# A change to a kernel

A Trainium2 kernel in raw Bass. Each change is traced through the code before it is run; then its result is given, and at the end why.

## The inputs

From the reference program:

~~~python
D_MODEL = 1024
BATCH = 1
SEQ = 512
DEPTH = 1
HEAD_DIM = 64
SB_HEADS = 8
SB_WIDTH = SB_HEADS * HEAD_DIM
RW_HEADS = 8
RW_WIDTH = RW_HEADS * HEAD_DIM
DECAY_LORA = 64
ICLR_LORA = 64
GATE_LORA = 160
N_BRANCHES = 2
SHIFT_WIDTH = 3 * RW_WIDTH + DECAY_LORA + ICLR_LORA + GATE_LORA
IN_COLS = 3 * SB_WIDTH + SHIFT_WIDTH + N_BRANCHES * D_MODEL
N_GROUPS = 4
EXPERTS_PER_GROUP = 8
N_EXPERTS = N_GROUPS * EXPERTS_PER_GROUP
TOP_K_IN_GROUP = 2
D_EXPERT = 512
Q_BLOCK = 128
NORM_EPS = 1e-6
GN_EPS = 64e-5
L2_EPS = 1e-12
kernel_name = 'hybrid_stickbreak_rwkv7_hmoe_block'
_drawn_inputs = setup_inputs
def setup_inputs(seed: int = 0) -> dict:
    key = jax.random.key(seed)
    ks = jax.random.split(key, 32)
    f32 = jnp.float32
    L = DEPTH
    def nrm(k, shape, scale):
        return jax.random.normal(k, shape, f32) * scale
    return {
        'x': nrm(ks[0], (BATCH, SEQ, D_MODEL), 1.0),
        'c': nrm(ks[1], (BATCH, D_MODEL), 1.0),
        'w_mod': nrm(ks[2], (L, D_MODEL, 6 * D_MODEL), 0.5 * D_MODEL ** -0.5),
        'b_mod': nrm(ks[3], (L, 6 * D_MODEL), 0.01),
        'norm_gains': 1.0 + nrm(ks[4], (L, 4, D_MODEL), 0.02),
        'w_in': nrm(ks[5], (L, D_MODEL, IN_COLS), D_MODEL ** -0.5),
        'gate_bias': nrm(ks[6], (L, N_BRANCHES * D_MODEL), 0.01),
        'shift_mu': jax.random.uniform(ks[7], (L, SHIFT_WIDTH), f32),
        'w0': nrm(ks[8], (L, RW_WIDTH), 0.5),
        'w_decay_up': nrm(ks[9], (L, DECAY_LORA, RW_WIDTH), 0.5 * DECAY_LORA ** -0.5),
        'a0': nrm(ks[10], (L, RW_WIDTH), 0.1),
        'w_iclr_up': nrm(ks[11], (L, ICLR_LORA, RW_WIDTH), ICLR_LORA ** -0.5),
        'w_gate_up': nrm(ks[12], (L, GATE_LORA, RW_WIDTH), GATE_LORA ** -0.5),
        'k_k': 0.85 + nrm(ks[13], (L, RW_WIDTH), 0.05),
        'k_a': 1.0 + nrm(ks[14], (L, RW_WIDTH), 0.05),
        'r_k': nrm(ks[15], (L, RW_HEADS, HEAD_DIM), 0.1),
        'lnx_w': 1.0 + nrm(ks[16], (L, RW_WIDTH), 0.02),
        'lnx_b': nrm(ks[17], (L, RW_WIDTH), 0.01),
        'w_o_sb': nrm(ks[18], (L, SB_WIDTH, D_MODEL), SB_WIDTH ** -0.5),
        'w_o_rw': nrm(ks[19], (L, RW_WIDTH, D_MODEL), RW_WIDTH ** -0.5),
        'w_out': nrm(ks[20], (L, D_MODEL, D_MODEL), D_MODEL ** -0.5),
        'w_group': nrm(ks[21], (L, D_MODEL, N_GROUPS), D_MODEL ** -0.5),
        'w_router': nrm(ks[22], (L, D_MODEL, N_EXPERTS), D_MODEL ** -0.5),
        'w_up1': nrm(ks[23], (L, N_EXPERTS, D_MODEL, D_EXPERT), D_MODEL ** -0.5),
        'w_up3': nrm(ks[24], (L, N_EXPERTS, D_MODEL, D_EXPERT), D_MODEL ** -0.5),
        'w_down': nrm(ks[25], (L, N_EXPERTS, D_EXPERT, D_MODEL), D_EXPERT ** -0.5),
    }
def setup_inputs(seed=0):
    import zlib
    import numpy as np
    out = dict(_drawn_inputs(seed))
    spreads = {}
    factors = {'gate_bias': 7.372, 'k_k': 4.407, 'lnx_w': 3.122, 'lnx_b': 8.0}
    for name, (base, spread) in spreads.items():
        noise = np.random.default_rng([zlib.crc32(name.encode()), seed]).standard_normal(out[name].shape)
        drawn = base * np.exp(spread * noise) if base else spread * noise
        out[name] = __import__('jax').numpy.asarray(drawn.astype(out[name].dtype))
    for name, factor in factors.items():
        out[name] = (out[name] * factor).astype(out[name].dtype)
    return out
~~~

## The kernel

This version passes the check below. Parts that the changes do not touch are left out, as marked.

~~~python
from contextlib import ExitStack
import numpy as np
import concourse.bass as bass
from concourse import mybir
F32 = mybir.dt.float32
F32R = mybir.dt.float32r
I32 = mybir.dt.int32
ALU = mybir.AluOpType
ACT = mybir.ActivationFunctionType
AX = mybir.AxisListType.X
P = 128
T = 512
# ... lines 13 to 16 left out
FT = W // P
HD = 64
NH = 8
C = 64
NCH = T // C
# ... lines 22 to 24 left out
CAP = 64
# ... lines 26 to 91 left out
def build(nc, x, c, w_mod, b_mod, gains, w_in, gate_bias, shift_mu, w0, w_decay_up, a0, w_iclr_up, w_gate_up,
# ... lines 93 to 95 left out
    with ctx:
        def sb(name, shape, dt=F32):
# ... lines 98 to 105 left out
        with (nc.sbuf_tensor("results", [P, D], F32R) as yo, nc.sbuf_tensor("key_rows", [P, 2, T], F32) as key_rows,
# ... lines 107 to 136 left out
        with nc.sbuf_tensor("under_back", [P, 12 * 2048 + 512], F32), nc.sbuf_tensor("back", [P, NSET, T], F32R) as back:
# ... lines 138 to 152 left out
        idx_i = sb("idx_i", [P, MAXB], I32)
        idx_now = sb("idx_now", [P, NSET], I32)
        nblk_i = sb("nblk_i", [1, 24], I32)
        ps = ctx.enter_context(nc.psum_tensor("ps", [P, 8, 512], F32))
        psf = ps[:, :, :].rearrange("p b n -> p (b n)")
        def K(name):
            a, w = CONST[name]
            return cst[:, a:a + w]
# ... lines 161 to 167 left out
        eps_rms, eps_gn, one, nowhere = (K("eps")[:, i:i + 1] for i in range(4))
# ... lines 169 to 175 left out
        s_MT, s_X, s_XT, s_Mak, s_Mrb, s_Mrk, s_W = 10, 11, 12, 14, 3, 7, 6
        s_H, s_y, s_y2 = 6, 10, 12
# ... lines 178 to 182 left out
        tok = {i: arena[:, i, :].rearrange("p (c f d) -> p c f d", c=NCH, f=FT) for i in (s_Vt, s_Bt, s_Kt, s_H)}
        chk = {i: arena[:, i, :].rearrange("p (f c t) -> p f c t", f=FT, c=NCH)
               for i in (s_MT, s_X, s_XT, s_Mak, s_Mrb, s_Mrk, s_W, s_B, s_Kd)}
# ... lines 186 to 219 left out
        sil, hid, hidT = (S(13, 1)[:, 256 * i:256 * i + 256] for i in range(3))
        acc = x1
        x1_stored, x1_rows = ([S(i)[:, D * h:D * h + D] for i in (0, 1, 15, 16)] for h in range(2))
        route2 = ST[:, :, :].rearrange("p b n -> p (b n)")
# ... lines 224 to 229 stand in the diff
            return a.rearrange("p (j q k) -> p j q k", j=2, k=KD // 2)
        def in_row_order(a):
            return a.rearrange("p (j q k) -> p q j k", j=2, k=KD // 2)
        def row_order(a):
# ... lines 234 to 238 left out
        def up_pair(u, k):
# ... lines 240 to 242 left out
            first, step = ((8, 2), (0, 15))[u - 1]
            return arena[:, first + q:first + q + step + 1:step, o:o + 512]
# ... lines 245 to 279 left out
        gram_done, gram_evac, invw_done, invw_evac, invx_done, invx_evac, invt_done, invt_evac = (sem(n) for n in (
            "gram_done", "gram_evac", "invw_done", "invw_evac", "invx_done", "invx_evac", "invt_done", "invt_evac"))
        hp_done, hp_evac, zc_done, zc_evac, sa_done, sa_evac, st_done, st_evac, yc_done, yc_evac = (sem(n) for n in (
            "hp_done", "hp_evac", "zc_done", "zc_evac", "sa_done", "sa_evac", "st_done", "st_evac", "yc_done", "yc_evac"))
# ... lines 284 to 320 left out
        HP_BANK = (0, 1, 6, 7)
# ... lines 322 to 328 left out
        EARLY = (0, 2, 1, 3)
# ... lines 330 to 341 left out
        before = {}
# ... lines 343 to 368 left out
        def ring_place(n):
            if slot_of[n] >= 5:
                return S({5: 6, 6: 11}[slot_of[n]], 2)
            at = {3: 4096, 4: 4096 + 2048}.get(slot_of[n], 4096 * slot_of[n])
# ... lines 373 to 421 left out
        def _(sp):
            sp.wait_ge(params_in, 16 * N_SMALL)
            for n, (name, src, width, sl) in enumerate(chunk_table):
# ... lines 425 to 449 left out
                sp.dma_start(ring_place(n).rearrange("p (k n) -> p k n", k=src.shape[1]), src).then_inc(ring_in[sl], 16)
# ... lines 451 to 521 left out
        def _(pool):
# ... lines 523 to 564 left out
            def output_weight_lower(half, k):
                pool.wait_ge(w_rounded, W_ROUNDED + KD * half + k + 1)
                nc.gpsimd.tensor_tensor(wo_lo[half][k], chunk(("WO1", "WO0")[half], KD)[:, k, :], wo_hi[half][k].bitcast(F32), ALU.subtract).then_inc(w_split, 1)
# ... lines 568 to 610 left out
        def _(act):
            links = [0]
            def link(ins):
                links[0] += 1
                ins.then_inc(act_link, 1)
# ... lines 616 to 645 left out
            def weight_upper(n):
# ... lines 647 to 650 left out
                A(upper(n), chunk(name, KD)[:, ks, cols], ACT.Copy).then_inc(w_rounded, 1)
            weight_upper(0)
            weight_upper(1)
            for k in range(KD):
# ... lines 655 to 663 left out
                A(h_hi[:, k, :], h_first[:, k, :], ACT.Copy).then_inc(h_rounded, 1)
            g = 0
            def evac(dst, func, **kw):
                nonlocal g
                act.wait_ge(pa_done, g + 1)
                bank = ps[:, g % 6, 0:T]
                ins = A(dst, bank[0:dst.shape[0], :], func, **kw)
                ins.then_inc(pa_evac, 1)
# ... lines 672 to 687 left out
            for f in range(FT):
                evac(S4(s_g)[:, f, :], ACT.Copy)
# ... lines 690 to 697 left out
            for f in range(FT):
                weight_upper(N_RW + 4 + f)
                evac(S4(s_q)[:, f, :], ACT.Copy, scale=HD ** -0.5)
            for f in range(FT):
                weight_upper(N_RW + 8 + f)
                evac(S4(s_ka)[:, f, :], ACT.Copy)
            act.wait_ge(tok_src, 1)
            for t in range(NT):
                evac(S4(s_va)[:, t, :], ACT.Copy)
            for n in range(0, 3 * NCH, 2):
                act.wait_ge(tr_done, n + 1)
                cc, dst = n % NCH, tok[(s_Vt, s_Bt, s_Kt)[n // NCH]]
                src = ps[0:64, n % 6, :].rearrange("p (f d) -> p f d", f=FT)
                A(dst[0:64, cc, :, :], src[:, :, 0:64], ACT.Copy)
                A(dst[64:128, cc, :, :], src[:, :, 64:128], ACT.Copy).then_inc(tr_act, 1)
            act.wait_ge(lora_in, 16 * 5)
            A(tri_r[:, 0, :], K("ntri"), ACT.Copy)
            A(tri_r[:, 1, :], K("nones"), ACT.Copy).then_inc(lora_tri, 1)
# ... lines 716 to 724 left out
            def round_term(h):
                act.wait_ge(sp_masked, h + 1)
                A(sp_hi[h % 2], e_buf[h % 2], ACT.Copy).then_inc(sp_rounded, 1)
# ... lines 728 to 733 left out
            def values_out(p):
                act.wait_ge(av_all, 2 * p + 2)
                A(S4(s_q)[:, p, :], ps[:, 6, :], ACT.Copy).then_inc(ysb_ready, 1)
# ... lines 737 to 746 left out
                gate_out(2 * p + 1)
            values_out(NH // 2 - 1)
            eyeb = K("eye").rearrange("p (o t) -> p o t", o=1).broadcast_to((P, FT * NCH, C))
            for place in (s_X, s_W):
                A(S(place).rearrange("p (g t) -> p g t", t=C), eyeb, ACT.Copy).then_inc(eye_copied, 1)
            act.wait_ge(gs_evac, KD)
            A(merged[:, :, :], merged[:, :, :], ACT.Sigmoid).then_inc(gs_ready, 1)
            def by_parity(a):
                return a.rearrange("p (c h) t -> p h c t", h=2)
            def w_out_of_psum(n):
                act.wait_ge(invw_done, n + 1)
                if n >= FT:
# ... lines 759 to 766 stand in the diff
                A(turned(s_XT, HD), turned(s_W, 0), ACT.Copy)
                A(turned(s_XT, 0), turned(s_W, HD), ACT.Copy).then_inc(invt_swap, 1)
            def output_evac(n):
                act.wait_ge(mix_done, KD + n + 1)
                if n >= 2:
                    act.wait_ge(sb_gated, n - 1)
                A(osb[:, n % 2, :], ps[:, 2 + n % 2, :], ACT.Copy).then_inc(osb_evac, 1)
            swap_halves(0)
# ... lines 775 to 780 left out
            for n in range(5 * FT):
                w_out_of_psum(n)
                if n % FT == FT - 1:
                    output_evac(n // FT + 3)
                    if n // FT < 3:
                        at = slice(2 * (n // FT), 2 * (n // FT) + 2)
                        A(h_hi[:, at, :], hT[:, at, :], ACT.Copy)
            act.wait_ge(dve_chunk, 8)
            act.wait_ge(sb_gated, KD)
            A(h_kept[:, :, :], hT[:, 6:KD, :], ACT.Copy).then_inc(h_rounded, 1)
            def gate_upper(i):
# ... lines 792 to 794 left out
                    arrived(act, f"GR{n // 2}")
                if i % 2 == 0 and n >= 2:
                    act.wait_ge(mix_done, 2 * KD + n - 1)
                A(hi, whole_, ACT.Copy).then_inc(w_rounded, 1)
            gate_upper(0)
            gate_upper(1)
            for b in range(4):
                act.wait_ge(hp_done, 2 * (b // 2) + 2)
                for f0 in range(2):
                    first = 4 * (b // 2) + (b + f0) % 2
                    A(tok[s_H][:, first:first + 3:2, f0::2, :],
                      ps[:, HP_BANK[b], :].rearrange("p (c f d) -> p c f d", c=2, f=FT)[:, :, f0::2, :],
                      ACT.Copy).then_inc(hp_evac, 1)
            act.wait_ge(modc_turned, 1)
            A(shift_row, ps[:, 3, P:P + NG + E], ACT.Copy)
            link(A(prow[0:32, :], ps[0:32, 3, 0:P], ACT.Copy))
            act.dma_start(mod_dram.rearrange("m (f p) -> (m f) p", p=P), prow[0:32, :]).then_inc(rows_moved, 16)
            act.wait_ge(h_split[1], KD // 2 + 1)
            A(h_hi[:, 6:KD, :], hT[:, 6:KD, :], ACT.Copy).then_inc(h_rounded, 1)
            gate_upper(2)
            gate_upper(3)
# ... lines 816 to 818 left out
            for cc in range(NCH):
# ... lines 820 to 822 left out
                A(SAs[:, cc % 2, :].rearrange("p (g b v) -> p g b v", b=2, v=HD),
                  ps[:, 4:6, 256:384].rearrange("p b (g v) -> p g b v", v=HD), ACT.Copy).then_inc(sa_evac, 1)
                act.wait_ge(yc_done, cc + 1)
                for a in (0, HD):
                    A(S4(s_y)[a:a + HD, :, C * cc:C * cc + C],
                      ps[HD - a:2 * HD - a, 7 if cc % 2 else 0, 0:256].rearrange("p (f t) -> p f t", f=FT),
                      ACT.Copy).then_inc(yc_evac, 1)
# ... lines 830 to 844 left out
            for f in range(FT):
                act.wait_ge(yrw_ready, f + 1)
                A(y_hi[f], S4(s_y)[:, f, :], ACT.Copy).then_inc(h_rounded, 1)
# ... lines 848 to 850 left out
            def output_weight_upper(half, k):
                A(wo_hi[half][k], chunk(("WO1", "WO0")[half], KD)[:, k, :], ACT.Copy).then_inc(w_rounded, 1)
            arrived(act, "WO1")
            for k in range(KD):
                output_weight_upper(0, k)
                act.wait_ge(merged_ready, k + 1)
                A(m_hi[k], merged[:, k, :], ACT.Copy).then_inc(h_rounded, 1)
# ... lines 858 to 866 left out
            for t in range(NT):
# ... lines 868 to 873 left out
                if t == NT - 1:
                    act.wait_ge(x1T_done, NT + 1)
                    A(x1T[:, t % 2, 0:4, :], ps[:, 2, :].rearrange("p (k t) -> p k t", k=4), ACT.Copy).then_inc(x1T_evac, 1)
# ... lines 877 to 879 left out
                if t < NT - 1:
                    act.wait_ge(x1T_done, t + 1)
                    A(x1T[:, t % 2, :, :], psf[:, 1024 * (t % 2):1024 * (t % 2) + D].rearrange("p (k t) -> p k t", k=KD),
                      ACT.Copy).then_inc(x1T_evac, 1)
# ... lines 884 to 893 left out
            A(hrow[0], ps[:, 0, :], ACT.Copy).then_inc(rows_moved, 1)
            act.wait_ge(factor_ready, 2)
            act.wait_ge(hg_done, 1)
            for k in range(KD):
                at = P * (k % 4) + CAP * (k // 4)
                A(hgT[:, k, :], ps[:, 0, at:at + CAP], ACT.Identity, scale=V("A1", k), bias=V("SH1", k)).then_inc(hg_ready, 1)
# ... lines 900 to 923 left out
            for t in range(NT):
                if t < 2:
                    A(row_order(x1_rows[t]), in_row_order(x1_stored[t]), ACT.Copy, scale=std2[:, t:t + 1]).then_inc(x1_ready, 1)
# ... lines 927 to 933 left out
        def _(dve):
            links = [0]
            def link(ins):
                links[0] += 1
                ins.then_inc(dve_link, 1)
                dve.wait_ge(dve_link, links[0])
            TT, TS, STT, CP = (nc.vector.tensor_tensor, nc.vector.tensor_scalar, nc.vector.scalar_tensor_tensor,
# ... lines 941 to 948 left out
            def mod_rows_out(j):
                dve.wait_ge(mod_done, j + 1)
                row, half = EARLY[j] // 2, EARLY[j] % 2
                CP(acc_e[:, row, 512 * half:512 * half + 512], ps[:, 5 + j % 2, :]).then_inc(acc_ready, 1)
            def late_steps(j, ks):
# ... lines 954 to 956 left out
                for k in ks:
                    if k == 0:
                        ins = TS(acc, src[:, k, :], V("silc", 0), None, ALU.mult)
                    else:
                        ins = STT(acc, src[:, k, :], V("silc", k), acc, ALU.mult, ALU.add)
# ... lines 962 to 980 left out
            def modulation_columns(half):
                at = 4 * half
                dve.wait_ge(modcol_done, half + 1)
                TT(V("SH1", at, 4), ps[:, 7, at:at + 4], V("bmod", at, 4), ALU.add)
                link(TT(V("A1", at, 4), ps[:, 7, 8 + at:12 + at], V("bmod", 8 + at, 4), ALU.add))
                STT(V("A1", at, 4), V("A1", at, 4), 1.0, V("g0", at, 4), ALU.add, ALU.mult).then_inc(modcol_ready, 1)
            def odd_rows(half):
                dve.wait_ge(modcol_ready, half + 1)
# ... lines 989 to 1019 left out
            for f in range(FT):
                ins = TS(S4(s_kk)[:, f, :], S4(s_k)[:, f, :], V("kk", f), None, ALU.mult)
            link(ins)
            TT(S(s_kk2), S(s_kk), S(s_kk), ALU.mult).then_inc(kk2_ready, 1)
            for f in range(FT):
                dve.wait_ge(pa_evac, 15 + f + 1)
                for cc in range(NCH):
                    sl = slice(C * cc, C * cc + C)
                    ins = nc.vector.tensor_tensor_scan(S4(s_cum)[:, f, sl], K("ones")[:, 0:C], S4(s_sig)[:, f, sl], 0.0,
# ... lines 1029 to 1042 left out
            ARv = S(s_AR, 2).rearrange("p (g a t) -> p g a t", a=2, t=C)
            P3 = lambda i: S(i).rearrange("p (g t) -> p g t", t=C)
# ... lines 1045 to 1047 left out
            for f in range(FT):
                ins = TS(S4(s_a)[:, f, :], S4(s_a)[:, f, :], V("ka", f), V("omka", f), ALU.mult, ALU.add)
            link(ins)
            link(TT(S(s_k), S(s_k), S(s_a), ALU.mult))
            weight_lower(N_RW + 6)
            for f in range(FT):
                ins = STT(S4(s_a)[:, f, :], S4(s_r)[:, f, :], V("rk", f), S4(s_k)[:, f, :], ALU.mult, ALU.mult)
            ins.then_inc(bonus_in, 1)
            TT(ARv[:, :, 1, :], P3(s_r), P3(s_P), ALU.mult)
            weight_lower(N_RW + 7)
            link(CP(PC[:, :], P3(s_P)[:, :, C - 1]))
            link(TT(S(s_Kd), S(s_k), S(s_Pi), ALU.mult))
            pcb = PC[:, :].rearrange("p (g o) -> p g o", o=1).broadcast_to((P, FT * NCH, C))
# ... lines 1061 to 1069 left out
            for n in range(1, 3 * NCH, 2):
                dve.wait_ge(tr_done, n + 1)
                cc, dst = n % NCH, tok[(s_Vt, s_Bt, s_Kt)[n // NCH]]
# ... lines 1073 to 1087 left out
            own = eb[:, 0:2048].rearrange("p (j q n) -> p j q n", j=4, q=4)
            dve.wait_ge(av_all, NH)
            for j in range(NH):
                dve.wait_ge(lcol_done, j + 1)
                TT(own[:, j % 4], ps[:, LATE_BANK[j], :].rearrange("p (q n) -> p q n", q=4),
                   K("ident").rearrange("p (o n) -> p o n", o=1).broadcast_to((P, 4, P)), ALU.mult).then_inc(lcol_evac, 1)
                dve.wait_ge(lcol_evac, j + 1)
                ins = nc.vector.tensor_reduce(modc[:, 4 * j:4 * j + 4].rearrange("p (q o) -> p q o", o=1), own[:, j % 4], AX, ALU.add)
            dve.wait_ge(av_all, NH)
            eyeb = K("eye").rearrange("p (o t) -> p o t", o=1).broadcast_to((P, FT * NCH, C))
            link(CP(P3(s_XT), eyeb))
            dve.wait_ge(eye_copied, 2)
            def mk(name, k=0):
                return K(name)[:, 64 * k:64 * k + 64].rearrange("p (o t) -> p o t", o=1).broadcast_to((P, NCH, C))
            def late_columns():
                link(TT(modc, modc, V("bl", 0, 32), ALU.add))
                for m, (plus, gi) in enumerate(((0.0, 0), (0.0, None), (1.0, 1), (0.0, 2))):
                    if gi is not None:
                        ins = STT(V("modc", 8 * m, 8), V("modc", 8 * m, 8), plus, V("gl", 8 * gi, 8), ALU.add, ALU.mult)
                link(ins)
                by_col = lambda m: V("modc", 8 * m, 8).rearrange("p (k o) -> p k o", o=1).broadcast_to((P, KD, NG + E))
                dve.wait_ge(wr_in, 32)
                TT(shift_wr, wr[:, :, :], by_col(1), ALU.mult)
                TT(wr[:, :, :], wr[:, :, :], by_col(2), ALU.mult).then_inc(modc_ready, 1)
            for f in range(FT):
                BA = psf[:, 0:1024].rearrange("p (c a t) -> p c a t", c=NCH, a=2)
                KA = psf[:, 3072:4096].rearrange("p (c a t) -> p c a t", c=NCH, a=2)
                MM = ps[:, 4 + f % 2, :].rearrange("p (c t) -> p c t", c=NCH)
                dve.wait_ge(gram_done, 3 * f + 1)
                TT(chk[s_MT][:, f], BA[:, :, 0, :], mk("strictU"), ALU.mult)
                nc.vector.copy_predicated(chk[s_XT][:, f, f % 2::2], mk("lvlU")[:, 0:NCH // 2].bitcast(I32), BA[:, f % 2::2, 0, :])
                nc.vector.copy_predicated(chk[s_W][:, f, 1 - f % 2::2], mk("lvlU")[:, 0:NCH // 2].bitcast(I32),
                                          BA[:, 1 - f % 2::2, 0, :])
                dve.wait_ge(gram_done, 3 * f + 2)
                TT(chk[s_Mrb][:, f], BA[:, :, 1, :], mk("inclU"), ALU.mult).then_inc(gram_evac, 1)
                nc.vector.copy_predicated(chk[s_X][:, f], mk("lvlL").bitcast(I32), MM).then_inc(gram_evac, 1)
                dve.wait_ge(gram_done, 3 * f + 3)
                TT(chk[s_Mak][:, f], KA[:, :, 0, :], mk("strictU"), ALU.mult)
# ... lines 1126 to 1143 stand in the diff
                hi, lo, whole_ = gate_half(i)
                dve.wait_ge(w_rounded, N_UNITS + i + 1)
                TT(lo, whole_, hi.bitcast(F32), ALU.subtract).then_inc(w_split, 1)
            PCv = PC[:, :].rearrange("p (f c) -> p f c", c=NCH)
            f4 = lambda a: a.rearrange("p (f v) -> p f v", f=FT)
            pairs = lambda a: a.rearrange("p (g b v) -> p g b v", b=2, v=HD)
            for cc in range(NCH):
                if cc == 0:
                    dve.wait_ge(hp_evac, 8)
                    CP(Zs[:, :], tok[s_H][:, 0, :, :].rearrange("p f v -> p (f v)")).then_inc(zc_evac, 1)
                else:
                    dve.wait_ge(zc_done, cc)
                    dve.wait_ge(sa_done, cc)
                    TT(pairs(Zs), ps[:, 4:6, 0:128].rearrange("p b (g v) -> p g b v", v=HD),
                       tok[s_H][:, cc, :, :].rearrange("p (g b) v -> p g b v", b=2), ALU.add).then_inc(zc_evac, 1)
                if cc < NCH - 1:
                    if cc == 0:
                        dve.wait_ge(st_done, 1)
                        CP(ST[:, 1, :], ps[:, 6, 0:256]).then_inc(st_evac, 1)
                    else:
                        dve.wait_ge(st_evac, cc)
                        pc1 = PCv[:, :, cc:cc + 1].broadcast_to((P, FT, HD))
# ... lines 1166 to 1200 left out
            bc = lambda a, n: a.broadcast_to((P, a.shape[1], n))
            ident3 = K("ident").rearrange("p (o q) -> p o q", o=1)
            io = K("iota64").rearrange("p (o n) -> p o n", o=1)
# ... lines 1204 to 1211 left out
            def choose(t0):
                t1 = t0 + 2
                of = lambda a: a[:, t0:t1]
                def first_max(vals, n, mx, oh_, tmp, idx):
                    link(TT(of(tmp), of(vals), bc(of(mx), n), ALU.is_lt))
                    link(STT(of(tmp), of(tmp), 64.0, io[:, :, 0:n].broadcast_to((P, 2, n)), ALU.mult, ALU.add))
                    link(nc.vector.tensor_reduce(of(idx), of(tmp), AX, ALU.min))
                    link(TT(of(oh_), io[:, :, 0:n].broadcast_to((P, 2, n)), bc(of(idx), n), ALU.is_equal))
# ... lines 1220 to 1222 left out
                og = of(ohg).rearrange("p t (g o) -> p t g o", o=1).broadcast_to((P, 2, NG, EG))
# ... lines 1224 to 1266 left out
            TT(picked, picked, o1(of_first).broadcast_to((P, NT, CAP)), ALU.mult).then_inc(factor_ready, 1)
# ... lines 1268 to 1281 left out
            TT(tm12, oh12, base.rearrange("p (o e) -> p o e", o=1).broadcast_to((P, N2, E)), ALU.mult).then_inc(factor_ready, 1)
# ... lines 1283 to 1298 left out
            for i in range(N2):
                TS(ohb[:, i, :], K("iota64")[:, 0:MAXB], blk_[:, i:i + 1], K("dest")[:, i:i + 1], ALU.is_equal, ALU.mult).then_inc(factor_ready, 1)
# ... lines 1301 to 1304 left out
            def rows_turned_in(count):
                dve.wait_ge(hg_done, count)
                for k in range(KD):
                    at = P * (k % 4) + CAP * (k // 4)
# ... lines 1309 to 1332 left out
            CP(slot_key, K("slot")[:, 0:NSET]).then_inc(back_step, 1)
# ... lines 1334 to 1386 left out
            for i in range(N2):
                TS(ohw[:, i, :], K("iota64")[:, 0:MAXB], blk_[:, i:i + 1], routf[:, i:i + 1], ALU.is_equal, ALU.mult).then_inc(factor_ready, 1)
# ... lines 1389 to 1426 left out
        def _(pe):
# ... lines 1428 to 1439 left out
            def mod_columns(i):
                pe.wait_ge(acc_ready, i + 1)
                row, half = EARLY[i] // 2, EARLY[i] % 2
# ... lines 1443 to 1516 left out
            for f in range(FT):
# ... lines 1518 to 1521 left out
                mm(ps[:, 6 + f % 2, :], K("blk"), S4(s_kk2)[:, f, :], start=True, stop=True).then_inc(pd_done, 1)
            for n in range(N_RW + 1, len(proj_tiles)):
                project(n)
            def bonus_sums():
                pe.wait_ge(bonus_in, 1)
                for f in range(FT):
                    if f >= 2:
                        pe.wait_ge(bonus_ready, f - 1)
                    mm(ps[:, 6 + f % 2, :], K("blk"), S4(s_bonus)[:, f, :], start=True, stop=True).then_inc(pd_done, 1)
            banks = [group() for _ in range(NT)]
            for n in range(len(proj_tiles), N_UNITS):
                pe.wait_ge(w_split, n + 1)
                for kk in range(2):
                    k = 2 * (n - len(proj_tiles)) + kk
                    hi, lo = upper(n)[:, kk, :], lower(n)[:, kk, :]
                    for t in range(NT):
                        at, b = slice(P * t, P * t + P), banks[t]
# ... lines 1539 to 1578 left out
            def values(p):
                pe.wait_ge(gs_evac, 2 * p + 2)
                pe.wait_ge(att_masked, 2 * p + 2)
                for j in range(NT):
                    for a in (0, HD):
                        h = 2 * p + a // HD
                        last = mm(ps[a:a + HD, 6, P * j:T], S4(s_va)[:, j, HD * h:HD * h + HD],
                                  e_buf[h % 2][:, OFF[j]:OFF[j] + WID[j]], start=(j == 0), stop=(j == NT - 1),
                                  skip_group_check=True)
                last.then_inc(av_all, 2)
            def gate(branch, n, ks, bank):
# ... lines 1590 to 1597 left out
                if branch == "GR":
                    for k in ks:
# ... lines 1600 to 1605 left out
                        mm(ps[:, bank, :], hi[:, k % 4, :], h_hi[:, k, :], start=(k == 0), stop=False)
                        mm(ps[:, bank, :], hi[:, k % 4, :], h_lo_late[k], start=False, stop=False)
                        last = mm(ps[:, bank, :], lo[:, k % 4, :], h_hi[:, k, :], start=False, stop=(k == KD - 1))
# ... lines 1609 to 1612 left out
                for k in ks:
                    last = mm(ps[:, bank, :], w[:, k, P * (n % 2):P * (n % 2) + P], hT[:, k, :], start=(k == 0), stop=(k == KD - 1))
# ... lines 1615 to 1642 left out
            def late_sum(j):
# ... lines 1644 to 1646 left out
                mm(ps[:, LATE_BANK[j], :], K("ones"), acc_l[j], start=True, stop=True).then_inc(lcol_done, 1)
# ... lines 1648 to 1650 left out
            for f in range(FT):
                def products(src, o):
                    for cc in range(NCH):
                        for a in (0, HD):
                            last = mm(psf[a:a + HD, o + P * cc:o + P * cc + P], chk[src][a:a + HD, f, cc, :],
                                      AR[a:a + HD, f, cc, :, :].rearrange("p a t -> p (a t)"), start=True, stop=True,
                                      skip_group_check=True)
# ... lines 1658 to 1668 left out
                for cc in range(NCH):
                    for a in (0, HD):
                        last = mm(ps[a:a + HD, 4 + f % 2, C * cc:C * cc + C], AR[a:a + HD, f, cc, 0, :],
                                  chk[s_B][a:a + HD, f, cc, :], start=True, stop=True, skip_group_check=True)
                last.then_inc(gram_done, 1)
                if f >= 1:
                    pe.wait_ge(gram_evac, 3 * f)
                products(s_Kd, 3072)
            pe.wait_ge(gram_evac, 3 * FT)
            for n in range(len(GRAM_FILL), 3):
# ... lines 1679 to 1714 stand in the diff
                    w_product(n)
                    attention_output(n // FT + 3, (n % FT,))
                if n >= 1:
                    pe.wait_ge(invw_evac, n)
                    pe.wait_ge(invt_swap, FT)
                    if n - 1 >= FT:
                        pe.wait_ge(invt_evac, n - FT)
# ... lines 1722 to 1724 left out
            pe.wait_ge(invt_evac, 5 * FT)
            pe.wait_ge(osb_evac, KD)
            pe.wait_ge(modc_ready, 1)
            tr(ps[0:32, 3, 0:P], V("modc", 0, 32), ident)
            for k in range(KD):
                last = mm(ps[:, 3, P:P + NG + E], K("ones"), shift_wr[:, k, :], start=(k == 0), stop=(k == KD - 1),
                          skip_group_check=True)
            last.then_inc(modc_turned, 1)
            for cc in range(NCH):
                at = 256 * (cc % 4 // 2)
                for f in range(FT):
                    bank = HP_BANK[2 * (cc // 4) + (f + cc) % 2]
                    for a in (0, HD):
                        q = other_half(f, cc, a)
                        last = mm(ps[q:q + HD, bank, at + HD * f:at + HD * f + HD], chk[s_Mak][a:a + HD, f, cc, :],
                                  tok[s_Vt][a:a + HD, cc, f, :], start=True, stop=True, skip_group_check=True)
                if cc % 4 == 3:
                    last.then_inc(hp_done, 2)
            fa = [(f, a) for f2 in range(0, FT, 2) for a in (0, HD) for f in (f2, f2 + 1)]
            for cc in range(NCH):
                cur = ST[:, cc % 2, :]
                def gate_part(at):
                    n, k = divmod(GR_PART * cc + at, KD)
                    gate("GR", n, (k, k + 1), 2 + n % 2)
                gate_part(0)
                if cc:
                    pe.wait_ge(st_evac, cc)
                    for f, a in fa:
                        o = other_half(f, cc, a)
                        last = mm(ps[o:o + HD, 4 + f % 2, HD * (f // 2):HD * (f // 2) + HD], AR[a:a + HD, f, cc, 0, :],
                                  cur[a:a + HD, HD * f:HD * f + HD], start=True, stop=True, skip_group_check=True)
# ... lines 1756 to 1758 left out
                for f, a in fa:
                    i = other_half(f, cc, a)
                    last = mm(ps[a:a + HD, 4 + f % 2, 256 + HD * (f // 2):256 + HD * (f // 2) + HD], chk[s_XT][i:i + HD, f, cc, :],
                              Zs[i:i + HD, HD * f:HD * f + HD], start=True, stop=True, skip_group_check=True)
                last.then_inc(sa_done, 1)
                gate_part(4)
                pe.wait_ge(sa_evac, cc + 1)
                sa = SAs[:, cc % 2, :]
                yb = 7 if cc % 2 else 0
                if cc >= 2:
                    pe.wait_ge(yc_evac, 2 * cc - 2)
                if cc == 0:
                    pe.wait_ge(hp_evac, 8)
                for f in range(FT):
                    for step in range(3):
                        for a in (0, HD):
                            if step < 2 and cc < NCH - 1:
                                turn, rows_, cols = (tok[s_Bt], sa, slice(HD * f, HD * f + HD)) if step == 0 else (
                                    tok[s_Kt], tok[s_Vt][:, cc, f, :], slice(0, HD))
                                last = mm(ps[a:a + HD, 6, HD * f:HD * f + HD], turn[a:a + HD, cc, f, :], rows_[a:a + HD, cols],
                                          start=(step == 0), stop=(step == 1), skip_group_check=True)
                                if (f, step, a) == (FT - 1, 1, HD):
                                    last.then_inc(st_done, 1)
                            if step > 0 or cc:
                                turn, moved = ((cur[:, HD * f:HD * f + HD], AR[:, f, cc, 1, :]),
                                               (sa[:, HD * f:HD * f + HD], chk[s_Mrb][:, f, cc, :]),
                                               (tok[s_Vt][:, cc, f, :], chk[s_Mrk][:, f, cc, :]))[step]
                                last = mm(ps[HD - a:2 * HD - a, yb, HD * f:HD * f + HD], turn[a:a + HD], moved[a:a + HD],
                                          start=(step == (0 if cc else 1)), stop=(step == 2), skip_group_check=True)
                last.then_inc(yc_done, 1)
            pe.wait_ge(yc_evac, 2 * NCH)
            for f in range(FT):
                mm(ps[:, GN_BANK[f], :], K("blk"), S4(s_y)[:, f, :], start=True, stop=True).then_inc(gn_sum, 1)
            pe.wait_ge(st_evac, NCH - 1)
            pe.wait_ge(zc_evac, NCH)
            for f in range(FT):
                pe.wait_ge(gn_sq, f + 1)
                pe.wait_ge(yrw_mean, f + 1)
                mm(ps[:, GN_BANK[4 + f], :], K("blk"), S4(s_y2)[:, f, :], start=True, stop=True).then_inc(gn_sqsum, 1)
# ... lines 1798 to 1800 left out
            for f in range(KD):
# ... lines 1802 to 1805 left out
                for k in range(FT):
# ... lines 1807 to 1809 left out
                    at = slice(P * f, P * f + P)
                    mm(ps[:, f % 4, :], orw_hi[k][:, at], y_hi[k], start=(k == 0), stop=False)
                    mm(ps[:, f % 4, :], orw_hi[k][:, at], y_lo[:, k, :], start=False, stop=False)
                    last = mm(ps[:, f % 4, :], orw_lo[k][:, at], y_hi[k], start=False, stop=(k == FT - 1))
                last.then_inc(mix_done, 1)
            def transposes_x1(t):
                if t:
                    pe.wait_ge(x1T_evac, t)
                for half in (1, 0):
                    pe.wait_ge(x1_ready, 2 * t + 2 - half)
                    for k in range(4 * half, 4 * half + 4):
                        last = tr(psf[:, 1024 * (t % 2) + P * k:1024 * (t % 2) + P * k + P], x1[:, t, P * k:P * k + P], ident)
                    if t == NT - 1 or half == 0:
                        last.then_inc(x1T_done, 1)
            def router_logits(t):
                pe.wait_ge(x1T_evac, t + 1 if t < NT - 1 else NT + 1)
                for k in range(KD):
                    last = mm(ps[:, 4 + t, 0:NG + E], x1T[:, t % 2, k, :], wr[:, k, :], start=(k == 0),
                              stop=(k == KD - 1), skip_group_check=True)
                last.then_inc(logit_done, 1)
            def output_products(half, t, k):
                if t == 0:
                    pe.wait_ge(h_split[1], H_SPLIT + k + 1)
                    pe.wait_ge(w_split, W_SPLIT + KD * half + k + 1)
                at, bank = slice(P * t, P * t + P), 4 * half + t
                mm(ps[:, bank, :], m_hi[k][:, at], wo_hi[half][k], start=(k == 0), stop=False)
                mm(ps[:, bank, :], m_lo[k][:, at], wo_hi[half][k], start=False, stop=False)
                return mm(ps[:, bank, :], m_hi[k][:, at], wo_lo[half][k], start=False, stop=(k == KD - 1))
# ... lines 1838 to 1889 left out
            def turned(u):
# ... lines 1891 to 1894 left out
            def send_back(u, t, bank):
                for h in range(2):
                    ins = mm(ps[:, bank + h, :], back[:, u, P * t:P * t + P], yo[:, 512 * h:512 * h + 512], start=True, stop=True)
# ... lines 1898 to 2010 left out
~~~

## The check

Each version is built for the chip and then run in the instruction-level simulator with its race detector on. The run must end, and the outputs must be finite and agree with the reference within bounds. A version can fail by a data race, a semaphore race, a deadlock, NaN or inf, wrong values, a read of memory that it has not written, or a refusal by the build. The simulator fills memory that was never written with NaN and refuses most reads of bytes that still belong to an earlier tile.

## Change 1, to the kernel above

~~~diff
--- before.py
+++ after.py
@@ -224,6 +224,8 @@
         key, w_slot, w_now, std2 = route2[:, 0:2 * NT], route2[:, 8:8 + MAXB], route2[:, 64:64 + NSET], route2[:, 72:72 + NT]
         slot_key = route2[:, 80:80 + NSET]
         selw = SAs[:, :, :].rearrange("p b n -> p (b n)")[:, 0:2 * NT * MAXB].rearrange("p (c t b) -> p c t b", c=2, t=NT)
+        def level_half(a, k, odd):
+            return a.rearrange("p (b h s) -> p b h s", h=2, s=2 ** k)[:, :, odd, :]
         def by_halves(a):
             return a.rearrange("p (q j k) -> p j q k", j=2, k=KD // 2)
         def halves_of(a):
@@ -759,8 +761,9 @@
                     act.wait_ge(invt_done, n - FT + 1)
                 else:
                     act.wait_ge(invt_swap, n + 1)
-                A(by_parity(chk[s_W][:, n % FT]), ps[:, 0:2, 0:256].rearrange("p h (c t) -> p h c t", t=C),
-                  ACT.Copy).then_inc(invw_evac, 1)
+                k = n // FT + 1
+                A(level_half(chk[s_W][:, n % FT].rearrange("p (u c) t -> p (u c t)", u=2), k, 0).rearrange("p (u b) s -> p u b s", u=2),
+                  ps[:, 0:2, 0:128].rearrange("p u (b s) -> p u b s", s=2 ** k), ACT.Copy).then_inc(invw_evac, 1)
             def swap_halves(f):
                 act.wait_ge(gram_evac, 3 * f + 1)
                 turned = lambda i, a: by_parity(chk[i][a:a + HD, f])[:, 1 - f % 2]
@@ -1126,18 +1129,24 @@
                 TT(chk[s_Mrk][:, f], KA[:, :, 1, :], mk("inclU"), ALU.mult).then_inc(gram_evac, 1)
                 if f == FT - 1:
                     late_columns()
-            def mk4(name, k):
-                return K(name)[:, 64 * k:64 * k + 64].rearrange("p (o u t) -> p o u t", o=1, u=1).broadcast_to((P, 2, NCH // 2, C))
+            def level_mask(name, k, odd, chunks):
+                half = level_half(K(name)[:, 64 * k:64 * k + 64], k, odd).rearrange("p (o b) s -> p o b s", o=1)
+                return half.broadcast_to((P, chunks, half.shape[2], 2 ** k)).bitcast(I32)
             for n in range(5 * FT):
                 k, f = n // FT + 1, n % FT
                 if k < 5:
                     dve.wait_ge(invx_done, n + 1)
-                    X_new = ps[:, 4:6, 0:256].rearrange("p h (c t) -> p h c t", t=C)
-                    nc.vector.copy_predicated(chk[s_X][:, f].rearrange("p (c h) t -> p h c t", h=2), mk4("lvlL", k).bitcast(I32),
-                                              X_new).then_inc(invx_evac, 1)
+                    for u in range(2):
+                        four = chk[s_X][:, f, NCH // 2 * u:NCH // 2 * u + NCH // 2].rearrange("p c t -> p (c t)")
+                        ins = nc.vector.copy_predicated(
+                            level_half(four, k, 0).rearrange("p (c b) s -> p c b s", c=NCH // 2), level_mask("lvlL", k, 0, NCH // 2),
+                            ps[:, 4 + u, 0:128].rearrange("p (c b s) -> p c b s", c=NCH // 2, s=2 ** k))
+                    ins.then_inc(invx_evac, 1)
                 dve.wait_ge(invt_done, n + 1)
-                nc.vector.copy_predicated(chk[s_XT][:, f], mk("lvlU", k).bitcast(I32),
-                                          ps[:, 6 + n % 2, :].rearrange("p (c t) -> p c t", c=NCH)).then_inc(invt_evac, 1)
+                nc.vector.copy_predicated(
+                    level_half(chk[s_XT][:, f].rearrange("p c t -> p (c t)"), k, 1).rearrange("p (c b) s -> p c b s", c=NCH),
+                    level_mask("lvlU", k, 1, NCH),
+                    ps[:, 6 + n % 2, 0:256].rearrange("p (c b s) -> p c b s", c=NCH, s=2 ** k)).then_inc(invt_evac, 1)
             dve.wait_ge(h_rounded, KD + 1)
             TT(h_kept[:, :, :], hT[:, 6:KD, :], h_kept[:, :, :].bitcast(F32), ALU.subtract).then_inc(h_split[1], 1)
             for i in range(2):
@@ -1679,36 +1688,39 @@
                 attention_output(n, range(FT))
             def other_half(f, cc, a):
                 return a if (f + cc) % 2 == 0 else HD - a
+            BANKS_IN_TURN = (0, 5, 2, 7, 4, 1, 6, 3)
+            def half_place(bank, cc, k):
+                return bank[:, C // 2 * cc:C // 2 * cc + C // 2].rearrange("p (b s) -> p b s", s=2 ** k)
             def w_product(n):
                 k, f = n // FT + 1, n % FT
                 if k > 1:
                     pe.wait_ge(invx_evac, n - FT + 1)
                 if n >= 1:
                     pe.wait_ge(invw_evac, n)
-                for cc in range(NCH):
+                for cc in BANKS_IN_TURN:
                     for a in (0, HD):
                         o = other_half(f, cc, a)
-                        last = mm(ps[o:o + HD, cc % 2, C * (cc // 2):C * (cc // 2) + C], chk[s_MT][a:a + HD, f, cc, :],
-                                  chk[s_X][a:a + HD, f, cc, :], start=True, stop=True, skip_group_check=True)
+                        last = mm(half_place(ps[o:o + HD, cc // 4, :], cc % 4, k), chk[s_MT][a:a + HD, f, cc, :],
+                                  level_half(chk[s_X][a:a + HD, f, cc, :], k, 0), start=True, stop=True, skip_group_check=True)
                 last.then_inc(invw_done, 1)
             def x_product(n):
-                f = n % FT
+                k, f = n // FT + 1, n % FT
                 if n >= 1:
                     pe.wait_ge(invx_evac, n)
-                for cc in range(NCH):
+                for cc in BANKS_IN_TURN:
                     for a in (0, HD):
                         i = other_half(f, cc, a)
-                        last = mm(ps[a:a + HD, 4 + cc % 2, C * (cc // 2):C * (cc // 2) + C], chk[s_XT][i:i + HD, f, cc, :],
-                                  chk[s_W][i:i + HD, f, cc, :], start=True, stop=True, skip_group_check=True)
+                        last = mm(half_place(ps[a:a + HD, 4 + cc // 4, :], cc % 4, k), chk[s_XT][i:i + HD, f, cc, :],
+                                  level_half(chk[s_W][i:i + HD, f, cc, :], k, 0), start=True, stop=True, skip_group_check=True)
                 last.then_inc(invx_done, 1)
             def xt_product(n):
-                f = n % FT
+                k, f = n // FT + 1, n % FT
                 if n >= 2:
                     pe.wait_ge(invt_evac, n - 1)
                 for cc in range(NCH):
                     for a in (0, HD):
-                        last = mm(ps[a:a + HD, 6 + n % 2, C * cc:C * cc + C], chk[s_W][a:a + HD, f, cc, :],
-                                  chk[s_XT][a:a + HD, f, cc, :], start=True, stop=True, skip_group_check=True)
+                        last = mm(half_place(ps[a:a + HD, 6 + n % 2, :], cc, k), chk[s_W][a:a + HD, f, cc, :],
+                                  level_half(chk[s_XT][a:a + HD, f, cc, :], k, 1), start=True, stop=True, skip_group_check=True)
                 last.then_inc(invt_done, 1)
             for n in range(5 * FT + 1):
                 if n < 5 * FT:
~~~

### Trace

1. The diff, hunk by hunk.
 - Hunk 1 adds `level_half`, a view of one of every two blocks of 2^k columns.
 - Hunk 2: the ACT evacuation of W (banks 0, 1) now writes only the even blocks of `chk[s_W]`, from 128 columns per bank.
 - Hunk 3: the DVE evacuations of X (banks 4, 5, now two instructions) and XT (bank 6 + n%2, 256 columns), with masks `lvlL` and `lvlU` cut to half.
 - Hunk 4: the PE products write 32 columns per chunk. Banks of W and X change from `cc % 2` to `cc // 4`, and the order becomes `BANKS_IN_TURN = (0, 5, 2, 7, 4, 1, 6, 3)`. No semaphore count changes.

2. Hunk 1, shapes. `level_half(a, k, odd)` on 64 columns at k=1 gives b=16, s=2. At k=3 it gives b=4, s=8; at k=5, b=1, s=32. Each holds 32 columns, so every operand has 32 moving columns.

3. Hunk 2. Does the evacuation put each chunk where PE computed it? The destination merges c and t (512 columns), giving blocks of stride 2·2^k, split with u=2.
 - At n=0, k=1: 128 blocks of 2, so u=2, b=64, s=2. The source `ps[:, 0:2, 0:128]` gives u=2, b=64, s=2.
 - Chunk 5 lies in bank 1 at columns 32 to 63, which is b 16 to 31 of u=1. In the destination that is flat column 256+64, chunk 5.
 - At n=8, k=3: 32 blocks of 8, so b=16, on both sides.
 - At n=19, k=5: 8 blocks of 32, so u=2, b=4, s=32. They match.
 The operand has a partition dim and three free dims, and ScalarE may read PSUM.

4. Are the odd blocks of W, no longer written, read anywhere? `x_product` takes `level_half(..., k, 0)` only. `xt_product` takes all 64 columns of W as stationary operand, so odd W columns become odd output rows. First question: never written, or NaN? `A(S(place)..., eyeb, ACT.Copy)` for `(s_X, s_W)` fills all of `s_W` first, with `dve.wait_ge(eye_copied, 2)` before the predicated copies. Odd blocks thus hold identity, Gram or older W values, all written. Second question: do they reach XT? The update of X is X·M·X in a lower block with odd row block and even column block; its transpose has even rows and odd columns. The upper mask must be zero in the odd rows, which its role in the passing recursion implies (the table itself is left out). The stale rows are dropped.

5. Hunk 3, X. At n=0, for u=0 and 1, `four` has 256 columns; its even half is c=4, b=16, s=2. The mask is [P,1,16,2] broadcast to four chunks, and the data `ps[:, 4 + u, 0:128]` is 4, 16, 2. At n=8 it is 4, 4, 8. At n=16 to 19, k=5, the branch `if k < 5` skips it. The single increment sits on the second copy. VectorE's queue is strict FIFO, and the two copies write disjoint chunks, so the second's completion covers both. `invx_evac` still counts 16.

6. Hunk 3, XT. `ps[:, 6 + n % 2, 0:256]` is c=8, b=32/2^k, s=2^k. PE writes chunk cc at `C // 2 * cc`, 32·cc. At n=0: 8, 16, 2; at n=8: 8, 4, 8; at n=19: 8, 1, 32. The mask takes odd columns of `lvlU`, as the destination does. The one PSUM input is the data, and destination and mask lie in SBUF: legal.

7. Semaphores. `invw_done`, `invx_done` and `invt_done` still rise once per n. At n=0 ACT waits for `invt_swap` 1; at n=4 for `invt_done` 1; at n=19 for 16. W's partial overwrite therefore follows the xt product of n-FT, and PE completes matmuls in program order, so the earlier x product is done too. Nothing new waits, and no cycle arises.

8. Hunk 4, `w_product`, which row and column tiles meet in a bank. Contraction reads partitions a; output goes to o = `other_half(f, cc, a)`. Under the old bank `cc % 2`, (f+cc)%2 was constant in one bank, so each bank half took output from one row tile only. Under `cc // 4` each bank holds both parities. For n=0, f=0, in issue order, as (row, column) and bank:
 - cc=0: (0,0), (64,64), bank 0
 - cc=5: (0,64), (64,0), bank 1
 - cc=2: (0,0), (64,64), bank 0
 - cc=7: (0,64), (64,0), bank 1
 - cc=4: (0,0), (64,64), bank 1
 - cc=1: (0,64), (64,0), bank 0
 - cc=6 in bank 1, cc=3 in bank 0.

9. Does the order keep two row tiles out of one bank half at once? From cc=7 to cc=4 it does not. The matmul cc=7, a=64 writes partitions 0 to 63 of bank 1, columns 96 to 127, from row tile 64. The very next, cc=4, a=0, writes partitions 0 to 63 of bank 1, columns 0 to 31, from row tile 0. No wait stands between them; the only increment is on the last matmul. Different columns do not help, because the Trainium skill (PSUM) says that different row tiles may not access one bank at the same time, and that such a pair raises `PSUM_COLLISION` in one bank × quadrant.

10. Is program order enough? Matmuls start and complete in order, but the Trainium skill (TensorE) describes matmuls in different row groups as concurrent, with starts about 4 ns apart. Tiles (64,0) and (0,0) are such a pair, so order of start and end does not separate their writes. For a middle trip, n=9, f=1: cc=7 gives (0,0), (64,64), then cc=4 gives (0,64); rows 64 and 0 meet at column tile 64 of bank 1. n=19, f=3 is the same. Bank 0 turns from cc=2 to cc=1 with two chunks of matmuls between, also without a wait.

11. `x_product` repeats it in bank 5: i = `other_half`, output a. At f=0, cc=7, a=0 is (64,0), a=64 is (0,64), then cc=4, a=0 is (0,0) and a=64 is (64,64). Between (64,0) and (0,0) lies one matmul of a different column tile, with no wait; between (0,64) and (64,64) one as well. `xt_product` stays a to a, and is clear.

12. Weighing. Layouts, masks, stale W columns and counts all close. What remains is the mixing of row tiles inside banks 0, 1, 4 and 5, met first in `w_product(0)` between cc=7 and cc=4. Whether the detector models conflicts within TensorE is not shown; if it does not, the arithmetic agrees and the version passes. The expectation is a reported PSUM bank conflict.

Verdict before the run: it fails with a data race (chance of passing: 40 in 100).

### Result

The version failed with a data race.

~~~text
PsumBankConflict: PSUM bank conflict (core 0): PE WRITE(ps) and the earlier PE WRITE(ps) both use PSUM bank 1, partitions 0-31, and nothing orders them: the earlier instruction is PE instruction #1358 and engine PE is only synchronized with PE instructions through #1346. PSUM collision: two Tensor Engine matmuls from different row tiles (stationary operands at SBUF partitions 64 and 0, tiling mode 64x64) write the same PSUM bank quadrant (partitions 0-63 and 0-63) without ordering. The PE array runs different row tiles of one tiling mode concurrently; on trn2 this is NRT error 1004 (PSUM_COLLISION) at 4 or more fp32 columns per matmul and silently wrong sums at 1-2 columns.
Prior Instruction I-4543 :  PE Matmult out=[dt.float32@ps_set+608:[[4096, 64], [1, 32]]] in=[dt.float32@arena_set+2251200:[[34816, 64], [4, 16], [1, 2]], dt.float32@arena_set+2249152:[[34816, 64], [1, 64]]] start_tensor_calc=True stop_tensor_calc=True tile_size=(64, 64) tile_position=(64, 0) 
Current Instruction I-4544 :  PE Matmult out=[dt.float32@ps_set+512:[[4096, 64], [1, 32]]] in=[dt.float32@arena_set+22784:[[34816, 64], [4, 16], [1, 2]], dt.float32@arena_set+20736:[[34816, 64], [1, 64]]] start_tensor_calc=True stop_tensor_calc=True tile_size=(64, 64) tile_position=(0, 0) 
~~~

## Trying a fix

Steps 8 and 9 found it: `out` at `ps_set+608` is cc=7 in bank 1, columns 96 to 127, from row tile 64; `+512` is cc=4 from row tile 0. Both write partitions 0-63. Step 11's banks 4 and 5 need the same repair: banks by `cc % 2`, with evacuations matching.

~~~diff
--- before.py
+++ after.py
@@ -227,4 +227,6 @@
         def level_half(a, k, odd):
             return a.rearrange("p (b h s) -> p b h s", h=2, s=2 ** k)[:, :, odd, :]
+        def parity_half(a, k, u):
+            return a[:, u::2, :].rearrange("p c (b h s) -> p c b h s", h=2, s=2 ** k)[:, :, :, 0, :]
         def by_halves(a):
             return a.rearrange("p (q j k) -> p j q k", j=2, k=KD // 2)
@@ -763,6 +765,8 @@
                     act.wait_ge(invt_swap, n + 1)
                 k = n // FT + 1
-                A(level_half(chk[s_W][:, n % FT].rearrange("p (u c) t -> p (u c t)", u=2), k, 0).rearrange("p (u b) s -> p u b s", u=2),
-                  ps[:, 0:2, 0:128].rearrange("p u (b s) -> p u b s", s=2 ** k), ACT.Copy).then_inc(invw_evac, 1)
+                for u in range(2):
+                    ins = A(parity_half(chk[s_W][:, n % FT], k, u),
+                            ps[:, u, 0:128].rearrange("p (c b s) -> p c b s", c=NCH // 2, s=2 ** k), ACT.Copy)
+                ins.then_inc(invw_evac, 1)
             def swap_halves(f):
                 act.wait_ge(gram_evac, 3 * f + 1)
@@ -1138,7 +1142,6 @@
                     dve.wait_ge(invx_done, n + 1)
                     for u in range(2):
-                        four = chk[s_X][:, f, NCH // 2 * u:NCH // 2 * u + NCH // 2].rearrange("p c t -> p (c t)")
                         ins = nc.vector.copy_predicated(
-                            level_half(four, k, 0).rearrange("p (c b) s -> p c b s", c=NCH // 2), level_mask("lvlL", k, 0, NCH // 2),
+                            parity_half(chk[s_X][:, f], k, u), level_mask("lvlL", k, 0, NCH // 2),
                             ps[:, 4 + u, 0:128].rearrange("p (c b s) -> p c b s", c=NCH // 2, s=2 ** k))
                     ins.then_inc(invx_evac, 1)
@@ -1701,5 +1704,5 @@
                     for a in (0, HD):
                         o = other_half(f, cc, a)
-                        last = mm(half_place(ps[o:o + HD, cc // 4, :], cc % 4, k), chk[s_MT][a:a + HD, f, cc, :],
+                        last = mm(half_place(ps[o:o + HD, cc % 2, :], cc // 2, k), chk[s_MT][a:a + HD, f, cc, :],
                                   level_half(chk[s_X][a:a + HD, f, cc, :], k, 0), start=True, stop=True, skip_group_check=True)
                 last.then_inc(invw_done, 1)
@@ -1711,5 +1714,5 @@
                     for a in (0, HD):
                         i = other_half(f, cc, a)
-                        last = mm(half_place(ps[a:a + HD, 4 + cc // 4, :], cc % 4, k), chk[s_XT][i:i + HD, f, cc, :],
+                        last = mm(half_place(ps[a:a + HD, 4 + cc % 2, :], cc // 2, k), chk[s_XT][i:i + HD, f, cc, :],
                                   level_half(chk[s_W][i:i + HD, f, cc, :], k, 0), start=True, stop=True, skip_group_check=True)
                 last.then_inc(invx_done, 1)
~~~

With banks by `cc % 2`, `(f + cc) % 2` is constant in a bank for one f, so each 64-partition half takes one row tile; the evacuation waits separate successive f. Chunk cc sits at column 32·(cc // 2) on both sides, and all counts stay. ScalarE now uses two copies in FIFO order, the increment on the second. The risks are the sliced four-dimensional views, and a masking or left-out-line fault that the early stop hid; both look small. Chance of passing: 87 in 100.

The patched version passed the check.

The pass bears out the cause for `w_product`. The failing run ended before `x_product`, so banks 4 and 5 were never tested alone, and the patched version was not run on a chip. The patch cures the fault: each bank half again takes one row tile, with no wait added, and the products keep their 32 columns. It gives up the grouping of four consecutive chunks per bank and the single ScalarE copy of W. `BANKS_IN_TURN` stays.

## Why change 1 failed

The deciding rule is in the Trainium skill's PSUM page: TensorE matmuls from different row tiles of one tiling mode may not write one PSUM bank and quadrant unordered.

Before the change, bank `cc % 2` held one parity of (f + cc), hence one row tile per bank half; that protected the same products. A chip would be harmed: the skill page measured error 1004 at 4 or more fp32 columns, and these write 32. This kernel was not run on one.

The trace in hindsight. Steps 8 and 9 decided it, and step 10 gives why program order does not save it.

Step 7 rests on left-out lines for the order of the x and xt products, and step 4 on the unprinted mask table, which it said. Step 12's doubt whether the detector models conflicts inside TensorE is settled: it does. The same mixing in `x_product` (step 11) was not reached by the failing run; in the patched version its banks 4 and 5 again take one row tile per half. The stale-W check fits that version's pass; the layouts of W and X in steps 3 and 5 were replaced by the patch, so its pass does not test them.

To carry over. When a change regroups matmul outputs among PSUM banks, tabulate row tile, column tile, tiling mode and bank for all matmuls that no wait or explicit drain separates, not only for neighbours: two row tiles of one tiling mode must not write one bank and quadrant unordered, even at disjoint columns.
